# A change to a kernel

A Trainium2 kernel in Tile for eight cores. Each change is traced through the code before it is run; then its result is given, and at the end why.

## The inputs

From the reference program:

~~~python
D_MODEL = 1024
BATCH = 1
SEQ = 1024
DEPTH = 1
CHUNK = 64
D_MIX = D_MODEL
RWKV_HEADS = 8
RWKV_HEAD_DIM = 64
RWKV_WIDTH = RWKV_HEADS * RWKV_HEAD_DIM
DECAY_RANK = 64
A_RANK = 64
GATE_RANK = 128
GN_EPS = 64e-5
ATTN_HEADS = 8
ATTN_HEAD_DIM = 64
ATTN_WIDTH = ATTN_HEADS * ATTN_HEAD_DIM
IDX_HEADS = 8
IDX_DIM = 64
MAX_TOPK = 256
Q_BLOCK = 64
REL_BUCKETS = 32
REL_MAX_DISTANCE = 128
D_FF = 4 * D_MODEL
PLE_DIM = 256
NORM_EPS = 1e-6
LN_EPS = 1e-6
NEG_INF = -1e30
RWKV_SPLITS = (RWKV_WIDTH, DECAY_RANK, RWKV_WIDTH, RWKV_WIDTH, A_RANK, GATE_RANK)
RWKV_COLS = sum(RWKV_SPLITS)
DSA_SPLITS = (ATTN_WIDTH, ATTN_WIDTH, ATTN_WIDTH, IDX_HEADS * IDX_DIM, IDX_DIM, IDX_HEADS)
DSA_COLS = sum(DSA_SPLITS)
IN_COLS = RWKV_COLS + DSA_COLS
kernel_name = 'hybrid_rwkv7_dsa_stream_block'
_drawn_inputs = setup_float32
def setup_float32(seed: int = 0) -> dict:
    key = jax.random.key(0)
    ks = iter(jax.random.split(key, 32))
    nrm = lambda shape, s: jax.random.normal(next(ks), shape, jnp.float32) * s
    gain = lambda shape: 1.0 + nrm(shape, 0.05)
    H, N = RWKV_HEADS, RWKV_HEAD_DIM
    return {
        'x': nrm((BATCH, SEQ, D_MODEL), 1.0),
        'p': nrm((DEPTH, BATCH, SEQ, PLE_DIM), 1.0),
        'w_in': nrm((DEPTH, D_MODEL, IN_COLS), D_MODEL ** -0.5),
        'shift_mu': jax.random.uniform(next(ks), (DEPTH, RWKV_COLS), jnp.float32),
        'rwkv_w0': nrm((DEPTH, RWKV_WIDTH), 1.0) - 1.0,
        'rwkv_w2': nrm((DEPTH, DECAY_RANK, RWKV_WIDTH), 0.5 * DECAY_RANK ** -0.5),
        'rwkv_a0': nrm((DEPTH, RWKV_WIDTH), 0.1),
        'rwkv_a2': nrm((DEPTH, A_RANK, RWKV_WIDTH), 0.5 * A_RANK ** -0.5),
        'rwkv_g2': nrm((DEPTH, GATE_RANK, RWKV_WIDTH), GATE_RANK ** -0.5),
        'rwkv_k_k': 0.85 + nrm((DEPTH, RWKV_WIDTH), 0.05),
        'rwkv_k_a': 1.0 + nrm((DEPTH, RWKV_WIDTH), 0.05),
        'rwkv_r_k': nrm((DEPTH, H, N), 0.1),
        'rwkv_ln_g': gain((DEPTH, RWKV_WIDTH)),
        'rwkv_ln_b': nrm((DEPTH, RWKV_WIDTH), 0.02),
        'idx_k_ln_g': gain((DEPTH, IDX_DIM)),
        'idx_k_ln_b': nrm((DEPTH, IDX_DIM), 0.02),
        'rel_bias': nrm((REL_BUCKETS, ATTN_HEADS), 0.5),
        'w_out': nrm((DEPTH, D_MIX, D_MODEL), D_MIX ** -0.5),
        'w_ffn1': nrm((DEPTH, D_MODEL, D_FF), D_MODEL ** -0.5),
        'w_ffn2': nrm((DEPTH, D_FF, D_MODEL), D_FF ** -0.5),
        'w_ple': nrm((DEPTH, PLE_DIM, D_MODEL), PLE_DIM ** -0.5),
        'w_ple_gate': nrm((DEPTH, D_MODEL, D_MODEL), D_MODEL ** -0.5),
        'norm_mix_pre': gain((DEPTH, D_MODEL)),
        'norm_mix_post': gain((DEPTH, D_MODEL)),
        'norm_ffn_pre': gain((DEPTH, D_MODEL)),
        'norm_ffn_post': gain((DEPTH, D_MODEL)),
        'norm_ple_pre': gain((DEPTH, D_MODEL)),
        'norm_ple_post': gain((DEPTH, D_MODEL)),
    }
def setup_float32(seed=0):
    import zlib
    import numpy as np
    out = dict(_drawn_inputs(seed))
    spreads = {}
    factors = {'rwkv_k_k': 19.687,
     'rwkv_ln_b': 4.167,
     'idx_k_ln_g': 2.935,
     'idx_k_ln_b': 19.26,
     'norm_ple_pre': 5.697}
    for name, (base, spread) in spreads.items():
        noise = np.random.default_rng([zlib.crc32(name.encode()), seed]).standard_normal(out[name].shape)
        drawn = base * np.exp(spread * noise) if base else spread * noise
        out[name] = __import__('jax').numpy.asarray(drawn.astype(out[name].dtype))
    for name, factor in factors.items():
        out[name] = (out[name] * factor).astype(out[name].dtype)
    return out
def setup_inputs():
    return {k: jnp.asarray(v).astype(jnp.bfloat16) for k, v in setup_float32(0).items()}
~~~

## The kernel

This version passes the check below. Parts that the changes do not touch are left out, as marked.

~~~python
import math
from contextlib import ExitStack
import ml_dtypes
import numpy as np
import concourse.bass as bass
from concourse import mybir
F32 = mybir.dt.float32
BF = mybir.dt.bfloat16
ACT = mybir.ActivationFunctionType
ALU = mybir.AluOpType
AX = mybir.AxisListType
GROUPS = [list(range(8))]
NEG = -1e30
N_BISECT = 16
# ... lines 15 to 22 left out
    return np.where(rel > 0, 16, 0) + np.where(n < 8, n, large)
def _consts():
    i = np.arange(128)
    s, t = i[:, None], i[None, :]
    ident = (s == t).astype(np.float32)
    mask_a = np.concatenate([s < t, s <= t, s < t, s <= t], 1).astype(np.float32)
    mask_l = (t < s).astype(np.float32)
    blk = np.stack([i < 64, i >= 64], 1).astype(np.float32)
    flip = (s + t == 127).astype(np.float32)
    cb = np.concatenate([ident, mask_a, mask_l, blk, flip], 1)
    u = np.arange(384) - 255
    oh = (np.arange(32)[:, None] == _bucket(u)[None, :]).astype(np.float32)
    oh[15] -= 1.0
    q, k = np.arange(1024)[:, None], np.arange(1024)[None, :]
    causal = np.where(k < (q // 64 + 1) * 64, 0.0, NEG)
    return [a.astype(ml_dtypes.bfloat16) for a in (cb, oh, causal)]
_OFF = {
    "wB1": 0, "wC1": 17408, "kv_all": 0, "wout": 33792, "wf1_0": 50176, "wf1_1": 66560, "wf1_2": 82944,
# ... lines 41 to 68 stand in the diff
    V, A, P, T, SP = nc.vector, nc.scalar, nc.gpsimd, nc.tensor, nc.sync
    es = ExitStack()
    x_in = ins["x"]
    out = outs[0]
    def mm(o, l, r, start=True, stop=True, **kw):
        return T.matmul(o, lhsT=l, rhs=r, start=start, stop=stop, **kw)
    pid_sp = SP.partition_id()
    pid_p = P.partition_id()
    pool = es.enter_context(tc.sbuf_pool(name="sb", bufs=1))
    class _Tiles:
        def tile(self, shape, dt, name, tag=None, bufs=1):
            kw = dict(tag=tag) if tag else {}
            return pool.tile(list(shape), dt, name=name, bufs=bufs, offset=_OFF[tag or name], **kw)
    keep = win = mid = tail = wout_p = wf1_p = _Tiles()
    ps = es.enter_context(tc.psum_pool(name="ps", bufs=1))
    def big(name):
        return ps.tile([128, 2, 512], F32, tag="big", bufs=2, name=name)
    def small(name, shape=(128, 512), dt=F32, tag="s"):
        return ps.tile(list(shape), dt, tag=tag, bufs=2 if tag == "s" else 1, name=name)
# ... lines 88 to 103 left out
    xb = keep.tile([128, 1024], BF, name="xb")
    xh = mid.tile([1, 1024], BF, name="xh")
    SP.dma_start(out=xb[:], in_=x_in[0, bass.ds(pid_sp * 128, 128), :])
    SP.dma_start(out=xh[:], in_=x_in[0, bass.ds((pid_sp * 128 + 1023) % 1024, 1), :])
    cb = keep.tile([128, cb_np.shape[1]], BF, name="cb")
    A.dma_start(out=cb[:], in_=nc.inline_tensor(cb_np, name="cb_c")[:, :])
    prn_ = mid.tile([8, 128], BF, name="prn_")
    A.dma_start(out=prn_[:], in_=ins["norm_mix_pre"][0].rearrange("(a b) -> a b", b=128))
    iln = mid.tile([128, 2, 64], BF, name="iln")
    A.dma_start(out=iln[:, 0, :], in_=ins["idx_k_ln_g"][0].partition_broadcast(128))
    A.dma_start(out=iln[:, 1, :], in_=ins["idx_k_ln_b"][0].partition_broadcast(128))
    ident = cb[:, 0:128]
    mask_a = cb[:, 128:640]
    mask_l = cb[:, 640:768]
    blk = cb[:, 768:770]
    flip = cb[:, 770:898]
# ... lines 120 to 127 left out
    prme = mid.tile([30, 128], BF, name="prme")
# ... lines 129 to 131 left out
    prm = mid.tile([20, 128], BF, name="prm")
# ... lines 133 to 135 left out
    tab = mid.tile([32, 8], BF, name="tab")
# ... lines 137 to 145 left out
    mhalf = keep.tile([128, 16], F32, name="mhalf")
    V.memset(mhalf[:], -0.5)
    warm = mid.tile([128, 1], F32, name="warm")
    A.activation(out=warm[:], in_=mhalf[:, 0:1], func=ACT.Exp)
    onesq = keep.tile([128, 128], BF, name="onesq")
    V.memset(onesq[:], 1.0)
    one11 = mid.tile([1, 1], BF, name="one11")
    V.memset(one11[:], 1.0)
    flag8 = mid.tile([1, 8], F32, name="flag8")
    V.memset(flag8[:], 1.0)
    V.memset(flag8[:, 0:1], 0.0)
    pw = mid.tile([128, N_BISECT + 2], F32, name="pw")
    for i in range(N_BISECT + 2):
        V.memset(pw[:, i:i + 1], 2.0 ** -i)
    qiZ = mid.tile([128, 8, 128], BF, name="qiZ")
    V.memset(qiZ[:], 0.0)
    rm = mid.tile([128, 4, 128], BF, name="rm")
    V.memset(rm[:], 1.0)
    V.memset(rm[:, :, 0:1], 0.0)
    madd = mid.tile([128, 1152], BF, name="madd")
    V.memset(madd[:, 0:128], 0.0)
    flag = mid.tile([1, 1], F32, name="flag")
    P.tensor_copy(out=flag[:], in_=flag8[:, bass.ds(pid_p, 1)])
    Hs = mid.tile([64, 8, 64], F32, name="Hs")
    V.memset(Hs[:, 0, :], 0.0)
    def heat(n, tag="s"):
        o = small("heat", tag=tag)
        for _ in range(n):
            mm(o[:], ident, mask_a)
    junk = mid.tile([128, 1024], BF, name="junk")
    def rstd(ss, n, width, eps, parts=128):
        v = keep.tile([128, 8], F32, tag="rsv", bufs=3, name="rsv")
        V.tensor_scalar(out=v[0:parts, 0:width], in0=ss, scalar1=1.0 / n, scalar2=eps, op0=ALU.mult, op1=ALU.add)
        r = keep.tile([128, 8], F32, tag="rsr", bufs=3, name="rsr")
        P.tensor_tensor(out=r[0:parts, 0:width], in0=v[0:parts, 0:width], in1=mhalf[0:parts, 0:width], op=ALU.pow)
        return r
    pn1 = mid.tile([128, 8], F32, name="pn1")
    pp1 = small("pp1", (128, 8), BF)
    T.transpose(pp1[:], prn_[:], ident[0:8, 0:8])
    V.tensor_copy(out=pn1[:], in_=pp1[:])
    sel = mid.tile([128, 128], F32, name="sel")
    V.tensor_copy(out=sel[:], in_=ident)
    ssx = mid.tile([128, 1], F32, name="ssx")
    A.activation(out=junk[:], in_=xb[:], func=ACT.Square, accum_out=ssx[:])
    ptv = small("ptv", (8, 384), tag="s")
    mm(ptv[:], tab[:], oh[:])
    tv = mid.tile([8, 384], BF, name="tv")
    A.copy(out=tv[:], in_=ptv[:])
    scr = es.enter_context(tc.tile_pool(name="scr", bufs=1, space=bass.MemoryType.DRAM)).tile([8, 384], BF, name="scr_t")
    SP.dma_start(out=scr[:], in_=tv[:])
    heat(9)
    ssh = mid.tile([1, 1], F32, name="ssh")
    junk1 = mid.tile([1, 1024], BF, name="junk1")
    V.tensor_tensor_reduce(out=junk1[:], in0=xh[:], in1=xh[:], scale=1.0, scalar=0.0, op0=ALU.mult, op1=ALU.add, accum_out=ssh[:])
    rsh = rstd(ssh[:], 1024, 1, 1e-6, parts=1)
    rs1 = rstd(ssx[:], 1024, 1, 1e-6)
    hb = mid.tile([128, 1024], BF, name="hb")
    V.tensor_scalar(out=hb[:], in0=xb[:], scalar1=rs1[:, 0:1], scalar2=None, op0=ALU.mult)
    hh = mid.tile([1, 1024], BF, name="hh")
    V.tensor_scalar(out=hh[:], in0=xh[:], scalar1=rsh[0:1, 0:1], scalar2=flag[:, 0:1], op0=ALU.mult, op1=ALU.mult)
    hT = mid.tile([128, 8, 129], BF, name="hT")
    pt = small("pt", (128, 8, 128), BF)
    for kt in range(8):
        T.transpose(pt[:, kt, :], hb[:, kt * 128:(kt + 1) * 128], ident)
    V.tensor_tensor(out=hT[:, 0:5, 1:129], in0=pt[:, 0:5, :], in1=pn1[:, 0:5].unsqueeze(2).to_broadcast([128, 5, 128]), op=ALU.mult)
    for kt in range(5, 8):
        A.activation(out=hT[:, kt, 1:129], in_=pt[:, kt, :], func=ACT.Copy, scale=pn1[:, kt:kt + 1])
    ph = small("ph", (128, 8))
    for kt in range(8):
        mm(ph[:, kt:kt + 1], hh[:, kt * 128:(kt + 1) * 128], one11[:])
    V.tensor_tensor(out=hT[:, :, 0], in0=ph[:], in1=pn1[:], op=ALU.mult)
    pq = small("pq", (128, 4, 128), tag="o")
    pki = small("pki", (128, 72), tag="o2")
    for kt in range(8):
        mm(pki[:], hT[:, kt, 1:129], wA[:, kt, 512:584], start=kt == 0, stop=kt == 7)
    st6 = mid.tile([128, 6], F32, name="st6")
    V.bn_stats(out=st6[:], in_=pki[:, 0:64])
    mv = mid.tile([128, 2], F32, name="mv")
    V.bn_aggr(out=mv[:], in_=st6[:])
    rki = rstd(mv[:, 1:2], 1.0, 1, 1e-6)
    for j in range(2):
        for kt in range(8):
            mm(pq[:, j, :], wA[:, kt, j * 128:(j + 1) * 128], hT[:, kt, 1:129], start=kt == 0, stop=kt == 7)
    prmT = keep.tile([128, 30], F32, name="prmT")
    ppe = small("ppe", (128, 30), BF)
    T.transpose(ppe[:], prme[:], ident[0:30, 0:30])
    V.tensor_copy(out=prmT[:], in_=ppe[:])
    omu = mid.tile([128, 14], F32, name="omu")
    V.tensor_scalar(out=omu[:], in0=prmT[:, 0:14], scalar1=-1.0, scalar2=1.0, op0=ALU.mult, op1=ALU.add)
    hpar = mid.tile([128, 16], F32, name="hpar")
# ... lines 236 to 242 stand in the diff
    A.activation(out=sg[:], in_=pki[:, 64:72], func=ACT.Sign)
    kn = mid.tile([128, 64], F32, name="kn")
    V.tensor_scalar(out=kn[:], in0=pki[:, 0:64], scalar1=mv[:, 0:1], scalar2=rki[:, 0:1], op0=ALU.subtract, op1=ALU.mult)
    V.tensor_tensor(out=kn[:], in0=kn[:], in1=iln[:, 0, :], op=ALU.mult)
    kn2 = mid.tile([128, 2, 64], BF, name="kn2")
    V.tensor_tensor(out=kn2[:], in0=kn[:].unsqueeze(1).to_broadcast([128, 2, 64]), in1=iln[:, 1:2, :].to_broadcast([128, 2, 64]), op=ALU.add)
    pkT = small("pkT", (128, 128), BF)
    T.transpose(pkT[:], kn2[:].rearrange("p a b -> p (a b)"), ident)
    kiT = mid.tile([128, 128], BF, name="kiT")
    kiT_copy = V.tensor_copy(out=kiT[:], in_=pkT[:])
    dg = mid.tile([128, 8, 128], BF, name="dg")
    for h in range(8):
        V.tensor_scalar(out=dg[:, h, :], in0=ident, scalar1=sg[:, h:h + 1], scalar2=None, op0=ALU.mult)
    for j in range(2, 4):
        for kt in range(8):
            mm(pq[:, j, :], wA[:, kt, j * 128:(j + 1) * 128], hT[:, kt, 1:129], start=kt == 0, stop=kt == 7)
    for i in range(2):
        A.activation(out=qiZ[64 * i:64 * i + 64, :, :].rearrange("p (j i) t -> p j i t", i=2)[:, :, i, :], in_=pq[64 * i:64 * i + 64, :, :], func=ACT.Copy, scale=0.125)
    ki_all = mid.tile([128, 8, 128], BF, name="ki_all")
    with tc.collective(replica_groups=GROUPS, shared_outs=[ki_all[:]], sems=1) as cc:
        (sm,) = cc.sems
        inc = cc.remote_dma_broadcast_einops(ki_all[:], kiT[:], remote_sem=sm, repeat="R p f -> S p R f")
        cc.wait_inc(sm, inc, acquire=[ki_all[:]])
# ... lines 266 to 271 left out
    w2a2 = mid.tile([128, 512], BF, name="w2a2")
    g2 = mid.tile([128, 512], BF, name="g2")
    SP.dma_start(out=w2a2[0:64, :], in_=ins["rwkv_w2"][0])
    SP.dma_start(out=w2a2[64:128, :], in_=ins["rwkv_a2"][0])
    cmask = mid.tile([128, 1024], BF, name="cmask")
    SP.dma_start(out=cmask[:], in_=nc.inline_tensor(cm_np, name="cm_c")[bass.ds(pid_sp * 128, 128), :])
    wdma(wC1[:, :, 512:1024], w_in[:, :, 2304:2816])
    SP.dma_start(out=g2[:], in_=ins["rwkv_g2"][0])
    wdma(wC2[:], w_in[:, :, 2816:3328])
    wdma(wC1[:, :, 0:512], w_in[:, :, 1792:2304])
    prow(prm, 16, 4, ins["rwkv_r_k"][0].rearrange("h n -> (h n)"))
    prow(prm, 0, 8, ins["norm_ffn_pre"][0])
    prow(prm, 8, 8, ins["norm_ple_pre"][0])
    lng = mid.tile([128, 2, 512], BF, name="lng")
    P.dma_start(out=lng[:, 0, :], in_=ins["rwkv_ln_g"][0].partition_broadcast(128))
    P.dma_start(out=lng[:, 1, :], in_=ins["rwkv_ln_b"][0].partition_broadcast(128))
    zs = mid.tile([128, 6, 128], BF, name="zs")
# ... lines 289 to 294 left out
    def z_group(idxs, pz):
        for n, m in enumerate(idxs):
            for (w, c, wd, po) in cols[m]:
                for kt in range(8):
                    mm(pz[po:po + wd, n * 129:n * 129 + 129], w[:, kt, c:c + wd], hT[:, kt, :], start=kt == 0, stop=kt == 7)
        for n, m in enumerate(idxs):
            mi = mus[m]
            zt = mid.tile([128, 128], F32, tag="zt", bufs=4, name="zt")
            A.activation(out=zt[:], in_=pz[:, n * 129 + 1:n * 129 + 129], func=ACT.Copy, scale=omu[:, mi:mi + 1])
            V.scalar_tensor_tensor(out=zrk[:, m, :] if m < 8 else zs[:, mi - 8, :], in0=pz[:, n * 129:n * 129 + 128],
                                   scalar=prmT[:, mi:mi + 1], in1=zt[:], op0=ALU.mult, op1=ALU.add)
    S = big("S")
    rls = {}
    def score_qk(h):
        rl = mid.tile([128, 2, 512], BF, tag="rl", bufs=3, name="rl")
        if h % 2 == 0:
            pr = big("pr")
            for half in range(2):
                mm(pr[:, half, :], qiZ[:, h, :], ki_all[:, 4 * half:4 * half + 4, :])
            A.activation(out=rl[:], in_=pr[:], func=ACT.Relu, scale=aw[:, h:h + 1])
        else:
            for half in range(2):
                pr = small("pr", tag=("o", "o2")[half])
                mm(pr[:], qiZ[:, h, :], ki_all[:, 4 * half:4 * half + 4, :])
                if half:
                    A.activation(out=rl[:, half, :], in_=pr[:], func=ACT.Relu, scale=aw[:, h:h + 1])
                else:
                    V.tensor_scalar(out=rl[:, half, :], in0=pr[:], scalar1=0.0, scalar2=aw[:, h:h + 1], op0=ALU.max, op1=ALU.mult)
        rls[h] = rl
    def score_acc(h):
        for half in range(2):
            mm(S[:, half, :], dg[:, h, :], rls[h][:, half, :], start=h == 0, stop=h == 7)
    rT = zrk[:, 0:4, :]
    kT0 = zrk[:, 4:8, :]
    kk = mid.tile([128, 4, 128], F32, name="kk")
    sq = mid.tile([128, 4, 128], BF, name="sq")
    ssk = mid.tile([128, 8], F32, name="ssk")
    rn = mid.tile([128, 8], F32, name="rn")
    rnb = mid.tile([128, 8, 64], BF, name="rnb")
    tz = mid.tile([128, 128], BF, name="tz")
    sgz = mid.tile([128, 128], BF, name="sgz")
    lw = mid.tile([128, 4, 128], F32, name="lw")
    cum = mid.tile([128, 4, 128], F32, name="cum")
    mc = mid.tile([128, 2, 4], F32, name="mc")
    ta = mid.tile([128, 4, 128], F32, name="ta")
    sa = mid.tile([128, 4, 128], F32, name="sa")
    k2 = mid.tile([128, 4, 128], F32, name="k2")
    e2 = mid.tile([128, 4, 128], F32, name="e2")
    e3 = mid.tile([128, 4, 128], F32, name="e3")
    d1 = mid.tile([128, 4], F32, name="d1")
    emid = mid.tile([128, 4], F32, name="emid")
    dw = mid.tile([64, 4, 2], F32, name="dw")
    qT = mid.tile([128, 4, 128], BF, name="qT")
    kv = mid.tile([128, 1024], BF, name="kv")
    prmL = keep.tile([128, 20], F32, name="prmL")
    def k_own(js):
        for j in js:
            for kt in range(8):
                mm(pk2[:, j, :], wC1[:, kt, 512 + j * 128:512 + (j + 1) * 128], hT[:, kt, 1:129], start=kt == 0, stop=kt == 7)
    def v_own(kts):
        for kt in kts:
            mm(pv2[:], hT[:, kt, 1:129], wC2[:, kt, :], start=kt == 0, stop=kt == 7)
    z_group([4, 5, 6], small("pz"))
# ... lines 358 to 378 stand in the diff
    for j in range(4):
        A.activation(out=lw[:, j, :], in_=pu[:, j, :], func=ACT.Tanh, scale=0.5, bias=hpar[:, j:j + 1])
# ... lines 381 to 387 stand in the diff
    V.tensor_copy(out=mc[:, 0, :], in_=cum[:, :, 63])
    V.tensor_copy(out=mc[:, 1, :], in_=cum[:, :, 127])
    for j in range(4):
        A.activation(out=ta[:, j, :], in_=pa[:, j, :], func=ACT.Tanh, scale=0.5, bias=hpar[:, 4 + j:5 + j])
    prn = small("prn", (128, 4, 128))
# ... lines 393 to 402 stand in the diff
    e1 = lw
# ... lines 404 to 409 stand in the diff
    V.tensor_scalar(out=sa[:], in0=ta[:], scalar1=-0.5, scalar2=-0.5, op0=ALU.mult, op1=ALU.add)
    V.tensor_tensor(out=sa[:], in0=sa[:], in1=kk[:], op=ALU.mult)
    A.activation(out=d1[:], in_=d1[:], func=ACT.Exp)
    A.activation(out=emid[:], in_=mc[:, 0, :], func=ACT.Exp)
    z_group([12, 13], small("pz"))
    kr = mid.tile([128, 4, 2, 128], BF, name="kr")
# ... lines 416 to 421 stand in the diff
    pm = small("pm", (64, 2, 4))
    for i in range(2):
        mm(pm[:, i, :], sel[:, 64 * i:64 * i + 64], mc[:, 1, :])
    pp = small("pp", (128, 20), BF)
    T.transpose(pp[:], prm[:], ident[0:20, 0:20])
    V.tensor_copy(out=prmL[:], in_=pp[:])
    bhat = mid.tile([128, 4, 128], BF, name="bhat")
    khat = mid.tile([128, 4, 128], BF, name="khat")
    d1b = d1[:].unsqueeze(2).to_broadcast([128, 4, 128])
    kru = mid.tile([128, 4, 2, 128], BF, name="kru")
    emb = emid[:].unsqueeze(2).to_broadcast([128, 4, 128])
    P.tensor_tensor(out=kru[:, :, 0, :], in0=kr[:, :, 0, :], in1=emb, op=ALU.mult)
# ... lines 434 to 449 stand in the diff
        cnt = mid.tile([128, 1], F32, tag="cnt", bufs=2, name="cnt")
        bj = mid.tile([128, 1024], BF, tag="bj", bufs=1, name="bj")
        V.scalar_tensor_tensor(out=bj[:], in0=sc[:], scalar=dl[:, 0:1], in1=base[:].to_broadcast([128, 1024]),
                               op0=ALU.subtract, op1=ALU.is_ge, accum_out=cnt[:])
        nbase = mid.tile([128, 1], F32, tag="base", bufs=2, name="nbase")
        V.scalar_tensor_tensor(out=nbase[:], in0=base[:], scalar=dl[:, 0:1], in1=steps[:, i + 1:i + 2], op0=ALU.add, op1=ALU.subtract)
        nd = mid.tile([128, 1], F32, tag="dl", bufs=3, name="nd")
        V.tensor_scalar(out=nd[:], in0=cnt[:], scalar1=255.5, scalar2=steps[:, i:i + 1], op0=ALU.is_ge, op1=ALU.mult)
        probe.update(dl=nd, base=nbase)
    count = iter(range(1, N_BISECT + 1))
    def next_bisect():
        i = next(count, None)
        if i is not None:
            bisect_step(i)
        return i
    vtok = mid.tile([128, 512], BF, name="vtok")
    khtok = mid.tile([128, 512], BF, name="khtok")
    nbtok = mid.tile([128, 512], BF, name="nbtok")
    Q = []
# ... lines 469 to 471 left out
    for j in range(4):
        T.transpose(ptr[:, j, :], zs[:, j, :], ident)
    A.copy(out=vtok[:], in_=ptr[:, 0:4, :].rearrange("p a b -> p (a b)"))
    AM = []
    def a_matrix(h):
        j, o = h // 2, 64 * (h % 2)
        pA = small("pA", (128, 4, 128), tag=("o", "o2")[h % 2])
        rhs = kr[o:o + 64, j, :, :].rearrange("p a b -> p (a b)")
        mm(pA[:, 0:2, :].rearrange("p a b -> p (a b)"), bbar[o:o + 64, j, :], rhs)
        mm(pA[:, 2:4, :].rearrange("p a b -> p (a b)"), kbar[o:o + 64, j, :], rhs)
# ... lines 482 to 484 left out
        if h % 2:
            A.copy(out=amf, in_=pAf)
# ... lines 487 to 490 left out
    def l_matrix(j):
        pL = big("pL")
        for i in range(2):
            o = 64 * i
            mm(pL[:, i, 0:128], kr[o:o + 64, j, 0, :], bbar[o:o + 64, j, :])
        V.tensor_tensor(out=Q[j][:, :, 128:256], in0=pL[:, :, 0:128], in1=mask_l.unsqueeze(1).to_broadcast([128, 2, 128]), op=ALU.mult)
    def pk(j):
        p_ = big("pk")
        for i in range(2):
            mm(p_[:, 0, i * 64:i * 64 + 64], AM[2 * j + i][:, 2, :], vtok[:, (2 * j + i) * 64:(2 * j + i) * 64 + 64])
        A.copy(out=Q[j][:, :, 64:128], in_=p_[:, 0, 0:128].rearrange("p (i c) -> p i c", i=2))
    def key_tok():
        P.tensor_tensor(out=khat[:], in0=kbar[:], in1=d1b, op=ALU.mult)
        P.tensor_tensor(out=kru[:, :, 1, :], in0=kr[:, :, 1, :], in1=emb, op=ALU.mult)
    def tok(src, dst):
# ... lines 506 to 508 left out
        A.copy(out=dst, in_=pt_[:].rearrange("p a b -> p (a b)"))
# ... lines 510 to 515 left out
    pk(0)
    Sf = S[:].rearrange("p a b -> p (a b)")
    sc = mid.tile([128, 1024], F32, name="sc")
    smax = mid.tile([128, 1], F32, name="smax")
    smin = mid.tile([128, 1], F32, name="smin")
    V.tensor_reduce(out=smin[:], in_=Sf, axis=AX.X, op=ALU.min)
    a_matrix(4)
    a_matrix(5)
    l_matrix(2)
    pk(1)
    V.tensor_tensor_reduce(out=sc[:], in0=Sf, in1=cmask[:], scale=1.0, scalar=-3e38, op0=ALU.add, op1=ALU.max, accum_out=smax[:])
    a_matrix(6)
    a_matrix(7)
    l_matrix(3)
    key_tok()
    ptr3 = small("ptr3", (128, 4, 128), BF)
    for j in range(4):
        T.transpose(ptr3[:, j, :], kru[:, j, 0, :], ident)
    pk(2)
# ... lines 535 to 543 stand in the diff
    lo0 = mid.tile([128, 1], F32, name="lo0")
    V.scalar_tensor_tensor(out=lo0[:], in0=rng[:], scalar=-(2.0 ** -12), in1=smin[:], op0=ALU.mult, op1=ALU.add)
    rng2 = mid.tile([128, 1], F32, name="rng2")
    V.tensor_scalar(out=rng2[:], in0=rng[:], scalar1=1.0 + 2.0 ** -10, scalar2=1e-30, op0=ALU.mult, op1=ALU.add)
    steps = mid.tile([128, N_BISECT + 2], F32, name="steps")
    V.tensor_scalar(out=steps[:], in0=pw[:], scalar1=rng2[:, 0:1], scalar2=None, op0=ALU.mult)
    dl = mid.tile([128, 1], F32, tag="dl", bufs=3, name="dl")
    V.memset(dl[:], 0.0)
    base = mid.tile([128, 1], F32, tag="base", bufs=2, name="base")
    V.tensor_tensor(out=base[:], in0=lo0[:], in1=steps[:, 1:2], op=ALU.add)
    probe = dict(dl=dl, base=base)
    wb = mid.tile([128, 8, 256], BF, name="wb")
    for q in range(2):
        pw_ = big("pw_")
        for n in range(2):
            mm(pw_[:, n, :], flip, wflip[:, 4 * q + 2 * n:4 * q + 2 * n + 2, :].rearrange("p a b -> p (a b)"))
        A.copy(out=wb[:, 4 * q:4 * q + 4, :].rearrange("p a b -> p (a b)"), in_=pw_[:].rearrange("p a b -> p (a b)"))
    P.tensor_scalar(out=sgz[:], in0=sgz[:], scalar1=0.5, scalar2=0.5, op0=ALU.mult, op1=ALU.add)
    rkp = mid.tile([128, 4, 128], BF, name="rkp")
    P.tensor_tensor(out=rkp[:], in0=rT, in1=k2[:], op=ALU.mult)
    rkc = mid.tile([128, 4, 2], BF, name="rkc")
    P.tensor_tensor(out=rkc[:], in0=blk.unsqueeze(1).to_broadcast([128, 4, 2]), in1=prmL[:, 16:20].unsqueeze(2).to_broadcast([128, 4, 2]), op=ALU.mult)
    dgw = mid.tile([64, 8, 64], F32, name="dgw")
    P.tensor_tensor(out=dgw[:], in0=sel[0:64, 0:64].unsqueeze(1).to_broadcast([64, 8, 64]),
                    in1=dw[:].rearrange("p j i -> p (j i)").unsqueeze(2).to_broadcast([64, 8, 64]), op=ALU.mult)
    kv_all = mid.tile([128, 8, 1024], BF, name="kv_all")
    with tc.collective(replica_groups=GROUPS, shared_outs=[kv_all[:]], sems=1) as cc:
        (sm,) = cc.sems
        inc = cc.remote_dma_broadcast_einops(kv_all[:], kv[:], remote_sem=sm, repeat="R p f -> S p R f")
# ... lines 573 to 582 left out
    gt_ = mid.tile([128, 512], F32, name="gtok")
    bon = mid.tile([128, 8], F32, name="bon")
    LG = mid.tile([128, 512], F32, name="LG")
    CC = mid.tile([128, 512], F32, name="CC")
    def bonus():
        pg = small("pg")
        mm(pg[:], sgz[:], g2[:])
        A.copy(out=gt_[:], in_=pg[:])
        pb = small("pb", (128, 8))
        for j in range(4):
            mm(pb[:, 2 * j:2 * j + 2], rkp[:, j, :], rkc[:, j, :])
        A.copy(out=bon[:], in_=pb[:])
        P.tensor_tensor(out=CC[:].rearrange("p (h c) -> p h c", h=8), in0=vtok[:].rearrange("p (h c) -> p h c", h=8),
                        in1=bon[:].unsqueeze(2).to_broadcast([128, 8, 64]), op=ALU.mult)
        P.tensor_tensor(out=CC[:], in0=CC[:], in1=lng[:, 1, :], op=ALU.add)
        P.tensor_tensor(out=CC[:], in0=CC[:], in1=gt_[:], op=ALU.mult)
        P.tensor_tensor(out=LG[:], in0=lng[:, 0, :], in1=gt_[:], op=ALU.mult)
# ... lines 600 to 648 left out
    R2T = mid.tile([64, 8, 128], BF, name="R2T")
    rec = mid.tile([64, 8, 128], F32, name="rec")
    Hr = mid.tile([64, 8, 64], F32, name="Hr")
    Hb = mid.tile([64, 8, 64], BF, name="Hb")
    mix = mid.tile([128, 1024], BF, name="mix")
    osq = mid.tile([128, 8, 64], F32, name="osq")
# ... lines 655 to 661 left out
        A.copy(out=pay[:, 4 * hg:4 * hg + 4, :], in_=pMG[hg][:])
# ... lines 663 to 674 left out
        A.copy(out=R2T[:, 4 * hg:4 * hg + 4, :], in_=pR[:])
# ... lines 676 to 682 left out
    A.copy(out=Hs[:, 1, :], in_=rec[:, 0, 64:128])
# ... lines 684 to 690 left out
        A.copy(out=Hs[:, r + 1, :], in_=pH[:, r - 1, :])
# ... lines 692 to 694 left out
    base, dl = probe["base"], probe["dl"]
    thr = mid.tile([128, 1], F32, name="thr")
    V.scalar_tensor_tensor(out=thr[:], in0=base[:], scalar=dl[:, 0:1], in1=steps[:, N_BISECT + 1:N_BISECT + 2], op0=ALU.add, op1=ALU.subtract)
    hi = mid.tile([128, 1], F32, name="hi")
    lo = mid.tile([128, 1], F32, name="lo")
    V.scalar_tensor_tensor(out=hi[:], in0=steps[:, N_BISECT:N_BISECT + 1], scalar=1.0 + 2.0 ** -5, in1=thr[:], op0=ALU.mult, op1=ALU.add)
    V.scalar_tensor_tensor(out=lo[:], in0=steps[:, N_BISECT:N_BISECT + 1], scalar=-(2.0 ** -5), in1=thr[:], op0=ALU.mult, op1=ALU.add)
    gt = mid.tile([128, 1024], BF, name="gt")
    chi = mid.tile([128, 1], F32, name="chi")
    V.tensor_scalar(out=gt[:], in0=sc[:], scalar1=hi[:, 0:1], scalar2=None, op0=ALU.is_ge, op1=ALU.add, accum_out=chi[:])
    eq = mid.tile([128, 1024], BF, name="eq")
    V.tensor_scalar(out=eq[:], in0=sc[:], scalar1=lo[:, 0:1], scalar2=None, op0=ALU.is_ge)
    need = mid.tile([128, 1], F32, name="need")
    V.tensor_scalar(out=need[:], in0=chi[:], scalar1=-1.0, scalar2=256.0, op0=ALU.mult, op1=ALU.add)
    pre = mid.tile([128, 1024], F32, name="pre")
    V.tensor_tensor_scan(out=pre[:], data0=eq[:], data1=gt[:], initial=0.0, op0=ALU.add, op1=ALU.subtract)
    V.scalar_tensor_tensor(out=eq[:], in0=pre[:], scalar=need[:, 0:1], in1=eq[:], op0=ALU.is_le, op1=ALU.mult)
    V.tensor_tensor(out=eq[:], in0=eq[:], in1=gt[:], op=ALU.max)
    V.tensor_scalar(out=madd[:, 128:1152], in0=eq[:], scalar1=1.0, scalar2=-NEG, op0=ALU.subtract, op1=ALU.mult)
# ... lines 714 to 722 left out
    with tc.collective(replica_groups=GROUPS, shared_outs=[Hr[:]], sems=1) as cc:
        (sm,) = cc.sems
        inc = cc.remote_dma_broadcast_einops(Hr[:], Hs[:], remote_sem=sm, rearrange="R p S f -> S p R f")
        cc.wait_inc(sm, inc, acquire=[Hr[:]])
# ... lines 727 to 732 left out
    def group_norm(pO):
        s1 = mid.tile([128, 8], F32, name="s1")
        V.tensor_reduce(out=s1[:], in_=pO[:], axis=AX.X, op=ALU.add)
        s2 = mid.tile([128, 8], F32, name="s2")
        V.tensor_reduce(out=s2[:], in_=osq[:], axis=AX.X, op=ALU.add)
        mean = mid.tile([128, 8], F32, name="mean")
        V.tensor_scalar(out=mean[:], in0=s1[:], scalar1=1.0 / 64, scalar2=None, op0=ALU.mult)
        msq = mid.tile([128, 8], F32, name="msq")
        V.tensor_tensor(out=msq[:], in0=mean[:], in1=mean[:], op=ALU.mult)
        var = mid.tile([128, 8], F32, name="var")
        V.scalar_tensor_tensor(out=var[:], in0=s2[:], scalar=1.0 / 64, in1=msq[:], op0=ALU.mult, op1=ALU.subtract)
        V.tensor_scalar(out=var[:], in0=var[:], scalar1=0.0, scalar2=None, op0=ALU.max)
        gr = rstd(var[:], 1.0, 8, 64e-5)
        yt = mid.tile([128, 8, 64], F32, name="yt")
        V.tensor_tensor(out=yt[:], in0=pO[:], in1=mean[:].unsqueeze(2).to_broadcast([128, 8, 64]), op=ALU.subtract)
        return gr, yt
    def group_out(gr, yt):
        ytf = yt[:].rearrange("p a b -> p (a b)")
        P.tensor_tensor(out=yt[:], in0=yt[:], in1=gr[:, 0:8].unsqueeze(2).to_broadcast([128, 8, 64]), op=ALU.mult)
        P.tensor_tensor(out=ytf, in0=ytf, in1=LG[:], op=ALU.mult)
        P.tensor_tensor(out=mix[:, 0:512], in0=ytf, in1=CC[:], op=ALU.add)
    postg = keep.tile([128, 3, 1024], BF, name="postg")
    pown = keep.tile([128, 256], BF, name="pown")
    for n, nm_ in enumerate(["norm_mix_post", "norm_ffn_post", "norm_ple_post"]):
        SP.dma_start(out=postg[:, n, :], in_=ins[nm_][0].partition_broadcast(128))
    SP.dma_start(out=pown[:], in_=ins["p"][0, 0])
    wple = tail.tile([128, 2, 1024], BF, name="wple")
    wdma(wple[:], ins["w_ple"][0].rearrange("(k p) c -> p k c", p=128))
    pD = small("pD", (128, 8, 64), tag="o2")
    den = mid.tile([128, 8], F32, name="den")
    def att_soft(h):
        nl = mid.tile([128, 1024], F32, tag="nl", bufs=2, name="nl")
        nm = mid.tile([128, 1], F32, tag="nm", bufs=2, name="nm")
        V.tensor_tensor_reduce(out=nl[:], in0=pls[h][:].rearrange("p a b -> p (a b)"), in1=bias[h % 3][:, 128:1152], scale=-1.0, scalar=3e38,
                               op0=ALU.add, op1=ALU.min, accum_out=nm[:])
        pe = mid.tile([128, 1024], BF, tag="pe", bufs=3, name="pe")
        A.activation(out=pe[:], in_=nl[:], func=ACT.Exp, scale=-1.0, bias=nm[:, 0:1], accum_out=den[:, h:h + 1])
# ... lines 770 to 773 left out
            T.transpose(ppt[:, kt, :], pe[:, kt * 128:(kt + 1) * 128], ident)
        return ppt
    def att_pt(h, ppt):
        pT = mid.tile([128, 8, 128], BF, tag="pT", bufs=2, name="pT")
        (A.copy if h in (1, 3, 4) else V.tensor_copy)(out=pT[:], in_=ppt[:])
        return pT
    def att_pv(h, pT):
        for kt in range(8):
            mm(pD[:, h, :], pT[:, kt, :], kv_all[:, kt, 512 + h * 64:512 + h * 64 + 64], start=kt == 0, stop=kt == 7)
    att_bias(1)
    P.tensor_copy(out=bias[2][:], in_=madd[:])
    att_bias(2)
    pes, pts = {}, {}
    pes[0] = att_soft(0)
    pes[1] = att_soft(1)
    for h in range(8):
        if h + 2 < 8:
            att_qk(h + 2)
# ... lines 792 to 798 stand in the diff
        if h + 3 < 8:
# ... lines 800 to 811 stand in the diff
    heat(4, "o")
    rden = mid.tile([128, 8], F32, name="rden")
    V.reciprocal(out=rden[:], in_=den[:])
    for c in range(2):
        V.tensor_tensor(out=mix[:, 512 + 256 * c:768 + 256 * c].rearrange("p (h c) -> p h c", h=4), in0=pD[:, 4 * c:4 * c + 4, :],
                        in1=rden[:, 4 * c:4 * c + 4].unsqueeze(2).to_broadcast([128, 4, 64]), op=ALU.mult)
    wf2 = []
    f2v = ins["w_ffn2"][0].rearrange("(k p) c -> p k c", p=128)
    for c in range(4):
        w = tail.tile([128, 8, 1024], BF, name=f"wf2_{c}")
        wdma(w[:], f2v[:, c * 8:(c + 1) * 8, :])
        wf2.append(w)
    wgate = tail.tile([128, 8, 1024], BF, name="wgate")
    wdma(wgate[:], ins["w_ple_gate"][0].rearrange("(k p) c -> p k c", p=128))
    def half_(n):
        return slice(512 * n, 512 * n + 512)
    def transposed(src, gcol, name):
        d = keep.tile([128, 8, 128], BF, tag="tT", bufs=2, name=name)
        for n in range(2):
# ... lines 831 to 833 left out
            if gcol is None:
                (V.tensor_copy if n else A.copy)(out=d[:, 4 * n:4 * n + 4, :], in_=pt_[:])
            else:
                V.tensor_tensor(out=d[:, 4 * n:4 * n + 4, :], in0=pt_[:],
                                in1=prmL[:, gcol + 4 * n:gcol + 4 * n + 4].unsqueeze(2).to_broadcast([128, 4, 128]), op=ALU.mult)
        return d
    def sumsq(parts, scale=1.0):
        ss2 = tail.tile([128, 2], F32, tag="ss2", bufs=2, name="ss2")
        for n, ap in enumerate(parts):
            jk = tail.tile([128, 512], BF, tag="jk", bufs=2, name="jk")
            A.activation(out=jk[:], in_=ap, func=ACT.Square, scale=scale, accum_out=ss2[:, n:n + 1])
        ss = tail.tile([128, 1], F32, tag="ss", bufs=2, name="ss")
        V.tensor_tensor(out=ss[:], in0=ss2[:, 0:1], in1=ss2[:, 1:2], op=ALU.add)
        return ss
    def post(pso, xin, gi, xout):
        ss = sumsq([pso[:, 0, :], pso[:, 1, :]])
        r = rstd(ss[:], 1024, 1, 1e-6)
        tmp = tail.tile([128, 1024], BF, tag="tmp", bufs=1, name="tmp")
        for n in range(2):
            V.scalar_tensor_tensor(out=tmp[:, half_(n)], in0=pso[:, n, :], scalar=r[:, 0:1], in1=postg[:, gi, half_(n)], op0=ALU.mult, op1=ALU.mult)
            V.tensor_tensor(out=xout[:, half_(n)], in0=tmp[:, half_(n)], in1=xin[:, half_(n)], op=ALU.add)
    mixT = transposed(mix[:], None, "mixT")
# ... lines 856 to 859 left out
    x2 = tail.tile([128, 1024], BF, name="x2")
    post(pm_, xb, 0, x2)
    pTp = small("pTp", (128, 2, 128), BF, tag="o")
    for kt in range(2):
        T.transpose(pTp[:, kt, :], pown[:, kt * 128:(kt + 1) * 128], ident)
    pT_ = tail.tile([128, 2, 128], BF, name="pT_")
    A.copy(out=pT_[:], in_=pTp[:])
    ple = tail.tile([128, 1024], BF, name="ple")
    for half in range(2):
        pp_ = small("pple", tag="o")
        for kt in range(2):
            mm(pp_[:], pT_[:, kt, :], wple[:, kt, half_(half)], start=kt == 0, stop=kt == 1)
        A.copy(out=ple[:, half_(half)], in_=pp_[:])
# ... lines 873 to 875 left out
    ss = sumsq([x2[:, half_(0)], x2[:, half_(1)]])
    r2 = rstd(ss[:], 1024, 1, 1e-6)
    dr2 = tail.tile([128, 128], BF, name="dr2")
    V.tensor_scalar(out=dr2[:], in0=ident, scalar1=r2[:, 0:1], scalar2=None, op0=ALU.mult)
    pr2 = small("pr2", (128, 128), tag="o2")
    mm(pr2[:], onesq[:], dr2[:])
    r2b = tail.tile([128, 128], F32, name="r2b")
    A.copy(out=r2b[:], in_=pr2[:])
    fT = []
    for g in range(8):
# ... lines 886 to 890 left out
        r1 = tail.tile([128, 4, 128], BF, tag="r1", bufs=2, name="r1")
        V.scalar_tensor_tensor(out=r1[:], in0=p1[:], scalar=0.0, in1=r2b[:].unsqueeze(1).to_broadcast([128, 4, 128]), op0=ALU.max, op1=ALU.mult)
        f = tail.tile([128, 4, 128], BF, name=f"fT{g}")
        A.activation(out=f[:], in_=r1[:], func=ACT.Square)
# ... lines 895 to 901 left out
    x3 = tail.tile([128, 1024], BF, name="x3")
# ... lines 903 to 906 left out
    ss = sumsq([x3[:, half_(0)], x3[:, half_(1)]])
    r3 = rstd(ss[:], 1024, 1, 1e-6)
    r3h = tail.tile([128, 1], F32, name="r3h")
    V.tensor_scalar(out=r3h[:], in0=r3[:, 0:1], scalar1=0.5, scalar2=None, op0=ALU.mult)
# ... lines 911 to 914 left out
    th = tail.tile([128, 1024], BF, name="th")
    gp = tail.tile([128, 1024], F32, name="gp")
    for n in range(2):
        A.activation(out=th[:, half_(n)], in_=pgt[:, n, :], func=ACT.Tanh, scale=r3h[:, 0:1])
        V.scalar_tensor_tensor(out=gp[:, half_(n)], in0=th[:, half_(n)], scalar=1.0, in1=ple[:, half_(n)], op0=ALU.add, op1=ALU.mult)
    ss = sumsq([gp[:, half_(0)], gp[:, half_(1)]], scale=0.5)
    r4 = rstd(ss[:], 1024, 1, 1e-6)
    r4h = tail.tile([128, 1], F32, name="r4h")
    V.tensor_scalar(out=r4h[:], in0=r4[:, 0:1], scalar1=0.5, scalar2=None, op0=ALU.mult)
    fin = tail.tile([128, 1024], BF, name="fin")
    tmp = tail.tile([128, 1024], BF, tag="tmp", bufs=1, name="tmp")
    for n in range(2):
        V.scalar_tensor_tensor(out=tmp[:, half_(n)], in0=gp[:, half_(n)], scalar=r4h[:, 0:1], in1=postg[:, 2, half_(n)], op0=ALU.mult, op1=ALU.mult)
        V.tensor_tensor(out=fin[:, half_(n)], in0=tmp[:, half_(n)], in1=x3[:, half_(n)], op=ALU.add)
    every = tail.tile([128, 8, 1024], BF, name="every")
    with tc.collective(replica_groups=GROUPS, shared_outs=[every[:]], sems=1) as cc:
        (sm,) = cc.sems
        inc = cc.remote_dma_broadcast_einops(every[:], fin[:], remote_sem=sm, repeat="R p f -> S p R f")
# ... lines 933 to 935 left out
~~~

## The check

Each version is built for the chip and then run in the instruction-level simulator with its race detector on. The run must end, and the outputs must be finite and agree with the reference within bounds. A version can fail by a data race, a semaphore race, a deadlock, NaN or inf, wrong values, a read of memory that it has not written, or a refusal by the build. The simulator fills memory that was never written with NaN and refuses most reads of bytes that still belong to an earlier tile. Tile gives a tile its slot at its first write; tiles of one tag take their slots in the order in which the code first writes them, while other ready work may be reordered; a deadlock over slots is found when the kernel is built.

## Change 1, to the kernel above

~~~diff
--- before.py
+++ after.py
@@ -41,28 +41,28 @@
     "wf1_3": 99328, "wf2_0": 16384, "wf2_1": 115712, "wf2_2": 132096, "wf2_3": 148480, "wgate": 164864, "every": 0,
     "wB2": 115712, "wA": 17408, "wC2": 126976, "nl": 16384, "rl": 135168, "postg": 181248, "pe": 148480,
     "wflip": 141312, "zrk": 145408, "sc": 115712, "wb": 119808, "pay": 24576, "rec": 28672, "pre": 123904,
-    "wple": 187392, "pT": 191488, "tT": 195584, "gp": 16384, "q0": 154624, "q1": 135168, "q2": 138240, "q3": 157696,
-    "madd": 160768, "bias0": 128000, "bias1": 130304, "bias2": 132608, "hT": 149504, "xb": 199680, "xh": 26752,
-    "qiZ": 151584, "Hs": 163072, "junk": 28800, "junk1": 30848, "hb": 32896, "hh": 34944, "dg": 157696,
-    "ki_all": 153632, "cmask": 165120, "lng": 167168, "kk": 169216, "lw": 0, "cum": 2048, "ta": 4096, "sa": 6144,
-    "k2": 171264, "e2": 8192, "e3": 10240, "kv": 169216, "zt": 173312, "kr": 12288, "kru": 175360, "dgw": 128000,
-    "bj": 165120, "gtok": 130048, "LG": 141312, "CC": 143360, "R2T": 145408, "Hr": 24576, "mix": 201728, "osq": 26624,
-    "gt": 173312, "eq": 177408, "yt": 24576, "x2": 0, "jk": 203776, "tmp": 191488, "ple": 32768, "r1": 2048,
-    "x3": 20480, "th": 22528, "fin": 24576, "cb": 205824, "zs": 14336, "rm": 155680, "w2a2": 159744, "g2": 179456,
-    "sq": 171264, "rnb": 6144, "qT": 147456, "bbar": 2048, "bhat": 16384, "khat": 151584, "kbar": 3072,
-    "vtok": 195584, "khtok": 16384, "nbtok": 180480, "am0": 196608, "am1": 197632, "am2": 198656, "am3": 201728,
-    "am4": 202752, "am5": 203776, "am6": 204800, "am7": 207648, "rkp": 132096, "Hb": 28672, "fT0": 4096, "fT1": 5120,
+    "wple": 187392, "pT": 191488, "tT": 195584, "gp": 16384, "q0": 128000, "q1": 131072, "q2": 134144, "q3": 137216,
+    "madd": 154624, "bias0": 140288, "bias1": 142592, "bias2": 144896, "hT": 149504, "xb": 199680, "xh": 26752,
+    "qiZ": 151584, "Hs": 156928, "junk": 28800, "junk1": 30848, "hb": 32896, "hh": 34944, "dg": 158976,
+    "ki_all": 161024, "cmask": 163072, "lng": 165120, "kk": 167168, "lw": 0, "cum": 2048, "ta": 4096, "sa": 6144,
+    "k2": 169216, "e2": 8192, "e3": 10240, "kv": 171264, "zt": 173312, "kr": 175360, "kru": 177408, "dgw": 151584,
+    "bj": 158976, "gtok": 140288, "LG": 161024, "CC": 163072, "R2T": 165120, "Hr": 24576, "mix": 201728, "osq": 26624,
+    "gt": 167168, "eq": 173312, "yt": 24576, "x2": 0, "jk": 203776, "tmp": 191488, "ple": 32768, "r1": 2048,
+    "x3": 20480, "th": 22528, "fin": 24576, "cb": 205824, "zs": 12288, "rm": 169216, "w2a2": 170240, "g2": 179456,
+    "sq": 171264, "rnb": 6144, "qT": 147200, "bbar": 16384, "bhat": 180480, "khat": 181504, "kbar": 123904,
+    "vtok": 195584, "khtok": 16384, "nbtok": 182528, "am0": 196608, "am1": 197632, "am2": 198656, "am3": 201728,
+    "am4": 202752, "am5": 203776, "am6": 204800, "am7": 207648, "rkp": 183552, "Hb": 28672, "fT0": 4096, "fT1": 5120,
     "fT2": 6144, "fT3": 7168, "fT4": 8192, "fT5": 9216, "fT6": 10240, "fT7": 11264, "oh": 36992, "tv": 37760,
-    "sel": 181504, "pown": 208672, "pT_": 2048, "r2b": 12288, "prn_": 38528, "iln": 38784, "prme": 39040,
-    "prm": 156704, "onesq": 209184, "kn": 26752, "kn2": 27008, "kiT": 33792, "tz": 7168, "sgz": 182016, "dr2": 5120,
-    "prmT": 156960, "pw": 182272, "rsv": 209440, "rsr": 209536, "prmL": 209632, "steps": 209728, "dl": 134912,
-    "mhalf": 209824, "omu": 157088, "hpar": 157152, "base": 135008, "cnt": 135072, "nm": 29696, "ss2": 207648,
-    "ss": 193536, "tab": 39296, "warm": 30848, "one11": 39328, "flag8": 39360, "flag": 39392, "pn1": 39424,
-    "ssx": 39456, "ssh": 39488, "st6": 28800, "mv": 28832, "aw": 157216, "sg": 34048, "ssk": 157248, "rn": 157280,
-    "mc": 15872, "d1": 15904, "emid": 15936, "dw": 182368, "smax": 152608, "smin": 152640, "rng": 152672,
-    "lo0": 152704, "rng2": 152736, "rkc": 133120, "bon": 133152, "thr": 26624, "hi": 26656, "lo": 26688, "chi": 26720,
-    "need": 26752, "den": 32768, "s1": 29760, "s2": 29792, "mean": 29824, "msq": 29856, "var": 29888, "rden": 32800,
-    "r3h": 26624, "r4h": 26656,
+    "sel": 184576, "pown": 208672, "pT_": 2048, "r2b": 12288, "prn_": 38528, "iln": 38784, "prme": 39040,
+    "prm": 153632, "onesq": 209184, "kn": 26752, "kn2": 27008, "kiT": 33792, "tz": 7168, "sgz": 153888, "dr2": 5120,
+    "prmT": 209440, "pw": 209568, "rsv": 209664, "rsr": 209760, "prmL": 209856, "steps": 209952, "dl": 210048,
+    "mhalf": 210144, "omu": 210208, "hpar": 210272, "base": 210336, "cnt": 210400, "nm": 210464, "ss2": 210528,
+    "ss": 210592, "tab": 210656, "warm": 210688, "one11": 210720, "flag8": 210752, "flag": 210784, "pn1": 210816,
+    "ssx": 210848, "ssh": 210880, "st6": 210912, "mv": 210944, "aw": 210976, "sg": 211008, "ssk": 211040,
+    "rn": 211072, "mc": 211104, "d1": 211136, "emid": 211168, "dw": 211200, "smax": 211232, "smin": 211264,
+    "rng": 211296, "lo0": 211328, "rng2": 211360, "rkc": 211392, "bon": 211424, "thr": 211456, "hi": 211488,
+    "lo": 211520, "chi": 211552, "need": 211584, "den": 211616, "s1": 211648, "s2": 211680, "mean": 211712,
+    "msq": 211744, "var": 211776, "rden": 211808, "r3h": 211840, "r4h": 211872,
 }
 def kernel(tc, ins, outs):
     nc = tc.nc
@@ -236,7 +236,7 @@
     V.tensor_scalar(out=hpar[:, 0:4], in0=prmT[:, 14:18], scalar1=0.5, scalar2=None, op0=ALU.mult)
     V.tensor_scalar(out=hpar[:, 4:12], in0=prmT[:, 22:30], scalar1=0.5, scalar2=None, op0=ALU.mult)
     V.tensor_scalar(out=hpar[:, 12:16], in0=prmT[:, 26:30], scalar1=-0.5, scalar2=1.0, op0=ALU.mult, op1=ALU.add)
-    heat(5)
+    heat(2)
     aw = mid.tile([128, 8], F32, name="aw")
     sg = mid.tile([128, 8], F32, name="sg")
     A.activation(out=aw[:], in_=pki[:, 64:72], func=ACT.Abs, scale=8 ** -0.5)
@@ -358,21 +358,19 @@
     z_group([7, 0, 1], small("pz"))
     V.tensor_tensor(out=kk[:], in0=kT0, in1=prmT[:, 18:22].unsqueeze(2).to_broadcast([128, 4, 128]), op=ALU.mult)
     z_group([2, 3], small("pz"))
+    A.activation(out=sq[:], in_=kk[:], func=ACT.Square)
     score_qk(0)
-    A.activation(out=sq[:], in_=kk[:], func=ACT.Square)
     score_qk(1)
+    z_group([8, 9], small("pz"))
     pss = small("pss", (128, 8))
     for j in range(4):
         mm(pss[:, 2 * j:2 * j + 2], sq[:, j, :], blk)
     V.tensor_scalar(out=ssk[:], in0=pss[:], scalar1=1e-24, scalar2=None, op0=ALU.max)
     P.tensor_tensor(out=rn[:], in0=ssk[:], in1=mhalf[:, 0:8], op=ALU.pow)
-    z_group([8, 9], small("pz"))
     A.activation(out=tz[0:64, :], in_=zs[0:64, 4, :], func=ACT.Tanh)
     V.tensor_copy(out=tz[64:128, :], in_=zs[64:128, 4, :])
     A.activation(out=sgz[:], in_=zs[:, 5, :], func=ACT.Tanh, scale=0.5)
-    V.tensor_copy(out=rnb[:], in_=rn[:].unsqueeze(2).to_broadcast([128, 8, 64]))
     score_acc(0)
-    score_qk(2)
     pu = small("pu", (128, 4, 128))
     for j in range(4):
         mm(pu[:, j, :], w2a2[0:64, j * 128:(j + 1) * 128], tz[0:64, :])
@@ -381,7 +379,9 @@
     pa = small("pa", (128, 4, 128))
     for j in range(4):
         mm(pa[:, j, :], w2a2[64:128, j * 128:(j + 1) * 128], tz[64:128, :])
+    score_qk(2)
     score_acc(1)
+    V.tensor_copy(out=rnb[:], in_=rn[:].unsqueeze(2).to_broadcast([128, 8, 64]))
     V.tensor_scalar(out=lw[:], in0=lw[:], scalar1=-0.5 * C_DECAY, scalar2=-0.5 * C_DECAY, op0=ALU.mult, op1=ALU.add)
     V.tensor_tensor_scan(out=cum[:].rearrange("p a b -> p (a b)"), data0=rm[:].rearrange("p a b -> p (a b)"),
                          data1=lw[:].rearrange("p a b -> p (a b)"), initial=0.0, op0=ALU.mult, op1=ALU.add)
@@ -393,10 +393,12 @@
     for j in range(4):
         mm(prn[:, j, :], rnb[:, 2 * j:2 * j + 2, :].rearrange("p a b -> p (a b)"), ident)
     V.tensor_tensor(out=cum[:], in0=cum[:], in1=mc[:, 0, :].unsqueeze(2).to_broadcast([128, 4, 128]), op=ALU.subtract)
+    V.tensor_tensor(out=kk[:], in0=prn[:], in1=kk[:], op=ALU.mult)
     score_qk(3)
     score_acc(2)
+    pk2 = small("pk2", (128, 4, 128))
+    k_own((0, 1))
     z_group([10, 11], small("pz"))
-    V.tensor_tensor(out=kk[:], in0=prn[:], in1=kk[:], op=ALU.mult)
     A.activation(out=e3[:], in_=cum[:], func=ACT.Exp, scale=-1.0)
     A.activation(out=e2[:], in_=cum[:], func=ACT.Exp)
     V.tensor_tensor(out=lw[:], in0=cum[:], in1=lw[:], op=ALU.subtract)
@@ -404,6 +406,7 @@
     V.tensor_tensor(out=d1[:], in0=mc[:, 1, :], in1=mc[:, 0, :], op=ALU.subtract)
     score_qk(4)
     score_acc(3)
+    k_own((2, 3))
     A.activation(out=e1[:], in_=lw[:], func=ACT.Exp)
     P.tensor_tensor(out=k2[:], in0=ta[:], in1=hpar[:, 8:12].unsqueeze(2).to_broadcast([128, 4, 128]), op=ALU.mult)
     P.tensor_tensor(out=k2[:], in0=k2[:], in1=hpar[:, 12:16].unsqueeze(2).to_broadcast([128, 4, 128]), op=ALU.add)
@@ -416,6 +419,9 @@
     P.tensor_tensor(out=kr[:, :, 1, :], in0=rT, in1=e2[:], op=ALU.mult)
     score_qk(5)
     score_acc(4)
+    A.copy(out=kv[:, 0:512], in_=pk2[:].rearrange("p a b -> p (a b)"))
+    pv2 = small("pv2", (128, 512))
+    v_own(range(0, 4))
     bbar = mid.tile([128, 4, 128], BF, name="bbar")
     V.tensor_tensor(out=bbar[:], in0=sa[:], in1=e3[:], op=ALU.mult)
     V.tensor_tensor(out=kr[:, :, 0, :], in0=kk[:], in1=e1[:], op=ALU.mult)
@@ -434,16 +440,14 @@
     P.tensor_tensor(out=bhat[:], in0=bbar[:], in1=d1b, op=ALU.mult)
     score_qk(6)
     score_acc(5)
+    v_own(range(4, 8))
     V.tensor_tensor(out=k2[:], in0=k2[:], in1=kT0, op=ALU.mult)
     kbar = mid.tile([128, 4, 128], BF, name="kbar")
     V.tensor_tensor(out=kbar[:], in0=k2[:], in1=e3[:], op=ALU.mult)
     score_qk(7)
     score_acc(6)
-    pk2 = small("pk2", (128, 4, 128))
-    k_own((0, 1))
     score_acc(7)
-    k_own((2, 3))
-    A.copy(out=kv[:, 0:512], in_=pk2[:].rearrange("p a b -> p (a b)"))
+    A.copy(out=kv[:, 512:1024], in_=pv2[:])
     A.activation(out=dw[:].rearrange("p j i -> p i j"), in_=pm[:], func=ACT.Exp)
     def bisect_step(i):
         dl, base = probe["dl"], probe["base"]
@@ -535,9 +539,6 @@
     for j in range(4):
         A.copy(out=Q[j][:, :, 0:64], in_=ptr3[:, j, :].rearrange("p (i c) -> p i c", i=2))
     pk(3)
-    pv2 = small("pv2", (128, 512))
-    v_own(range(8))
-    A.copy(out=kv[:, 512:1024], in_=pv2[:])
     tok(bhat, nbtok[:])
     rng = mid.tile([128, 1], F32, name="rng")
     V.tensor_tensor(out=rng[:], in0=smax[:], in1=smin[:], op=ALU.subtract)
@@ -792,7 +793,7 @@
         ppt = att_tr(h, pes[h])
         if h:
             att_pv(h - 1, pts[h - 1])
-        if h == 0:
+        if h == 1:
             A.copy(out=Hb[:], in_=Hr[:])
             for g in range(8):
                 mm(pO[:, g, :], R2T[:, g, :], Hb[:, g, :], start=False, stop=True, skip_group_check=True)
@@ -800,12 +801,12 @@
             att_bias(h + 3)
         if h + 2 < 8:
             pes[h + 2] = att_soft(h + 2)
-        if h == 0:
+        if h == 1:
             A.activation(out=osq[:], in_=pO[:], func=ACT.Square)
         pts[h] = att_pt(h, ppt)
-        if h == 1:
+        if h == 2:
             gn = group_norm(pO)
-        if h == 3:
+        if h == 4:
             group_out(*gn)
     heat(3, "o")
     att_pv(7, pts[7])
~~~

### Trace

1. Hunks, in order.
- `_OFF`: new byte offsets for q0 to q3, bias, kr, kru, bbar, kbar, zs, qT, R2T, LG, CC, rkp and most small tiles.
- `heat(5)` becomes `heat(2)`: dummy matmuls, tag "s".
- `z_group([8, 9])` moves above `pss`. The `rnb` copy and `score_qk(2)` move below `pa`.
- The `kk` product by `prn` moves up. `pk2` (tag "s") and `k_own` run earlier.
- The copy to `kv[:, 0:512]` moves up, and `pv2` (tag "s") starts earlier with `v_own` split 0-3 and 4-7.
- The late `pv2` block is removed. Its copy now stands after `score_acc(7)`.
- Attention loop: `Hb`, the `pO` matmuls and `osq` move to h == 1, `group_norm` to h == 2, `group_out` to h == 4.

2. Space. The highest offset is `r4h` at 211872 and its slot is 32 bytes, so the end is 211904. The limit is 224 KiB less 16 KiB and small reserves, about 212,800 bytes. This leaves about 900 bytes, provided neighbours do not overlap by accident. Tail sums: `prmT` 120 bytes at 209440 reaches 209560, before `pw` at 209568. `pw` holds 18 × 4 = 72 bytes. `rsv` 3 × 32 fills 209664 to 209760, `rsr` reaches 209856, `prmL` 80 reaches 209936. `steps` 72 reaches 210024, `dl` 3 × 32 reaches 210144, `mhalf` 64 reaches 210208, and `omu` 56 and `hpar` 64 reach 210336. `base`, `cnt`, `nm`, `ss2` and `ss` take 64 each. All fit.

3. Does Q overwrite live weights? Each q region spans 3072 bytes, so q0 to q3 cover 128000 to 140288. wC2 is 8 × 512 × 2 = 8192 bytes, 126976 to 135168, and rl is 3 × 2048, 135168 to 141312. The old late `v_own(range(8))` would have read wC2 after Q was filled. Now the last wC2 read is `v_own(range(4, 8))`, and the last rl read is `score_acc(7)`. Both stand before the first printed write of Q, in `l_matrix`. Moving the block and the map fit together.

4. zs at 12288 and lw, cum, ta, sa from 0 lie inside wB1 (0 to 17408). The width 1088 is r, decay and k; the decay columns belong to m = 8. `z_group([8, 9])` issues all its matmuls before its first zs write, and the later groups are v. The exact `cols` lines are left out, but `tz` reading zs[4] right after this group agrees. rnb (6144 to 7168) is written later still, and tz starts at 7168. sa at 6144 is written after `prn` has read rnb and `pa` has read tz.

5. bbar at 16384 to 17408 is the end of wB1, written after all six z groups. khtok shares that address. Its source `khat` is formed in `key_tok`, called after `l_matrix(3)` and `a_matrix(7)`, the last readers of bbar; bhat is formed earlier. kbar at 123904 lies in wB2 (to 126976) and is written after `z_group([12, 13])`. pre takes its bytes only after the bisection.

6. Region 151584 to 175360. dgw takes qiZ's 2048 bytes after `score_qk(7)`. bj takes dg's (158976) after `score_acc(7)`. LG takes ki_all's (161024). CC takes cmask's (163072), read last when sc is made. k2 (169216 to 171264) covers rm and w2a2: rm is read by the cum scan and w2a2 by pu and pa, all before k2's first write. kv (171264) covers sq, read by `pss` before the first kv copy. gt covers kk, and eq covers zt. kr, kru, g2, bhat, khat, nbtok, rkp and sel then run from 175360 to 185088 end to end.

7. postg (181248 to 187392) covers khat, nbtok, rkp and sel. Its loads come after the state work in the code; some readers and the call of `bonus` are in left-out lines. R2T shares lng's bytes, 165120 to 167168, and lng is read in `bonus`. Nothing `bonus` reads comes from R2T, so even a late call would leave only an orderable release. No cycle is shown.

8. qT at 147200 is the odd one: 1024 bytes to 148224. zrk is [128, 8, 128] in F32 and ends at 149504, so all 1024 bytes are shared. The first write of qT is left out. The last zrk reader is the Pool `rkp` product, which needs only rT and k2. If qT's write stands earlier it waits for the release, and rkp does not wait on qT. pe starts at 148480, clear of qT; pe ends at 154624, where madd starts.

9. PSUM tag "s", two slots. pk2 holds one through `pz` for [10, 11] and for [12, 13], which pass through the other in turn. The kv copy frees pk2, then pv2 takes a slot. Next `pm` is written and is read only by the `dw` Exp, printed after the pv2 copy. Then `pp` is a third tile while pv2 and pm are both held. Is this a deadlock?

10. pp's transpose needs a slot. pm's only reader, `A.activation(out=dw[:]...)`, needs pm's matmuls and dw's own bytes at 211200, which no other tile uses. It does not need pp. pv2's remaining writes are to a tile that already has its slot, and its copy does not need pp either. Neither is a first write in tag "s", so they may be scheduled ahead of pp. Nothing between them reads prmL: rkc does, much later. The wait resolves.

11. Accumulation. pv2 stops after kt 3 and resumes at 4 with start only at kt 0; other matmuls go to other banks, since the slot is held. The Trainium skill's PSUM page says a first matmul clears bits only over its own bank and quadrants, so the partial sum survives. pk2's four column groups each finish before the next starts.

12. `score_qk(2)` later still precedes `score_acc(2)`; rl has three slots and at most two or three are pending. `rn` is written before the `rnb` copy, and `kk` is multiplied by `prn` after the prn matmuls and before `sa` and `kr` use it.

13. Attention. Trip 0 no longer touches pO. Trip 1 makes Hb from Hr, adds to pO and later squares it. Trip 2 runs `group_norm`, reading pO and osq, and yt takes Hr's bytes (24576) after the Hb copy. Trip 4 runs `group_out`, before `transposed(mix...)`. pO's tag is left out; the old loop also held it across a trip in which ppt was written, so one longer hold adds one more reuse of ppt's slot, freed by `att_pt`.

14. Weighing: no certain fault was found. The riskiest places are pp as a third "s" tile, closed by dw depending only on pm, and Q over wC2, closed by `v_own(range(4, 8))` standing first. The left-out qT and bonus lines remain a small doubt. The forecast is that the version will pass.

Verdict before the run: it passes the check (chance of passing: 82 in 100).

### Result

The version deadlocked.

~~~text
concourse.bass_interp.DeadlockException: Deadlock detected!
Tile pp_697 (needed by I-698, InstMatmult from kernel.py::432) is waiting for a slot of tag 's' of pool 'ps' (bufs=2); all of that tag's slots are held by pm_694, pv2_686.
If the tiles on a line above must be live at the same time, raise bufs= for their tag or give some of them another tag.
Core 0, ins I-699, InstTensorCopy from kernel.py::433 deadlocked waiting for instruction I-698, InstMatmult from kernel.py::432 to complete in instruction I-699
Core 0, ins I-707, InstMatmult from kernel.py::74 deadlocked waiting for instruction I-698, InstMatmult from kernel.py::432 to start in instruction I-707
Core 0, ins I-708, InstMatmult from kernel.py::74 deadlocked waiting for instruction I-707, InstMatmult from kernel.py::74 to start in instruction I-708
Core 0, ins I-709, InstActivation from kernel.py::314 deadlocked waiting for instruction I-707, InstMatmult from kernel.py::74 to complete in instruction I-709
Core 0, ins I-709, InstActivation from kernel.py::314 deadlocked waiting for instruction I-708, InstMatmult from kernel.py::74 to complete in instruction I-709
Core 0, ins I-710, InstMatmult from kernel.py::74 deadlocked waiting for instruction I-708, InstMatmult from kernel.py::74 to start in instruction I-710
Core 0, ins I-714, InstMatmult from kernel.py::74 deadlocked waiting for instruction I-713, InstMatmult from kernels/tile_o
~~~

## Trying a fix

The message says that `pp`, third tile of tag "s" with two slots, waits while `pm` and `pv2` hold both. Step 9 reached this state, but step 10's release does not happen. TensorE order puts `score_qk(6)` behind the `pp` transpose: I-707, a matmul of line 74, waits for I-698 to start. I-709, a Relu of `score_qk`, waits for I-707 and I-708. The `dw` Exp, the only reader of `pm`, stands after those Relus on ScalarE, and `v_own(range(4, 8))` stands after the transpose on TensorE. Starting `pv2` before `pm` set this off; earlier only `pm` and `pp` overlapped. The message is cut after I-714. A repair can free one slot before `pp`. Reading `pm` at once does so and keeps the early `pv2`; no other printed "s" sequence holds three.

~~~diff
--- before.py
+++ after.py
@@ -429,4 +429,5 @@
     for i in range(2):
         mm(pm[:, i, :], sel[:, 64 * i:64 * i + 64], mc[:, 1, :])
+    A.activation(out=dw[:].rearrange("p j i -> p i j"), in_=pm[:], func=ACT.Exp)
     pp = small("pp", (128, 20), BF)
     T.transpose(pp[:], prm[:], ident[0:20, 0:20])
@@ -449,5 +450,4 @@
     score_acc(7)
     A.copy(out=kv[:, 512:1024], in_=pv2[:])
-    A.activation(out=dw[:].rearrange("p j i -> p i j"), in_=pm[:], func=ACT.Exp)
     def bisect_step(i):
         dl, base = probe["dl"], probe["base"]
~~~

The Exp needs only the `pm` matmuls, already issued from `sel` and `mc`, and `dw` has its own 32 bytes at 211200. It then releases `pm`, `pp` takes that slot, and `pv2` keeps the other until its copy. No byte or slot is added. What remains is what the deadlock hid: the new map where left-out lines write `qT` or call `bonus`. The printed lines show no conflict, so passing is likelier than not. Chance of passing: 80 in 100.

The patched version passed the check.

The run confirms that reading `pm` before `pp` ends the deadlock and that nothing hidden behind it fails the check; the patched version was not run on a chip. The patch cures the fault and keeps the early `pv2`. It gives up only the later place of the `dw` Exp on ScalarE. The cause's "earlier only `pm` and `pp` overlapped" is false: `pk2` too was live beside `pm`, after `pp` was freed.

## Why change 1 failed

The deciding rule comes from the message: the ordering found no way past the blocked transpose on TensorE. A slot must therefore be freed by work that waits neither for that first write nor, in its engine's order, behind an instruction that does.

In the kernel before the change `pk2` and `pv2` began after `pp`, so at `pp`'s first write `pm` alone was held and the second slot was free.

On a chip. The build stops while the instructions are being ordered, so no program exists and nothing reaches a chip.

The trace in hindsight. Steps 9 and 10 found the place and asked the right question; step 10 closed it wrongly. It said the remaining `pv2` writes and the `dw` Exp "may be scheduled ahead of pp". That took it for granted that ready work could be reordered here, and looked only at data dependences.

The order that decided it stood in the printed code: everything that would have freed either holder came, on TensorE or ScalarE, after the transpose that had no slot.

Step 7 also left `bhat` out: it ends at 181504 and `postg` starts at 181248, so 256 bytes are shared. Steps 7 and 8 lean on data dependence alone for `R2T` and `qT`, where the lines that settle the order are left out. The patched version passed with all three overlaps in place, so none of them fails the check.

To carry over. When a change opens a PSUM tile earlier, count the tiles of its tag still live at each later first write. If all slots are held, see that at least one holder can be finished and read without waiting for that write, either for its data or behind it in an engine's order. A last read that stands in the code before that write, as in the patch, is the plain way; as this run shows, being free of data dependence on it is not enough.
